# A change to a kernel

A Trainium2 kernel in raw Bass. Each change is traced through the code before it is run; then its result is given, and at the end why.

## The inputs

From the reference program:

~~~python
D_MODEL = 1024
BATCH = 1
SEQ = 1024
DEPTH = 1
CHUNK = 64
D_MIX = D_MODEL
GLA_W = D_MIX // 2
GLA_HEADS = 4
GLA_DV = GLA_W // GLA_HEADS
GLA_DK = GLA_DV // 2
GLA_QK_W = GLA_HEADS * GLA_DK
GLA_GATE_RANK = 16
GLA_GATE_TAU = 16.0
HGRN_W = D_MIX // 4
HGRN_HEADS = 4
HGRN_DV = HGRN_W // HGRN_HEADS
HGRN_DK = 64
HGRN_QK_W = HGRN_HEADS * HGRN_DK
SB_W = D_MIX - GLA_W - HGRN_W
SB_HEADS = 4
SB_DH = SB_W // SB_HEADS
SB_BLOCK = 128
IN_WIDTHS = (GLA_QK_W, GLA_QK_W, GLA_W, GLA_GATE_RANK, GLA_W,
             HGRN_QK_W, HGRN_QK_W, HGRN_W, HGRN_W,
             SB_W, SB_W, SB_W, SB_W)
D_IN = sum(IN_WIDTHS)
EPS = 1e-6
ROPE_THETA = 500000.0
Q_BLOCK = 128
A_HEADS = 8
A_KV_HEADS = 2
A_HEAD_DIM = 64
A_ROT_DIM = A_HEAD_DIM // 4
IDX_HEADS = 8
IDX_DIM = 64
IDX_ROT_DIM = IDX_DIM // 4
INDEX_TOPK_MAX = 256
B_HEADS = 8
B_Q_RANK = 256
B_KV_RANK = 128
B_NOPE_DIM = 64
B_ROPE_DIM = 32
B_V_DIM = 64
D_FF = 2816
CONV_WIDTH = 3
A_Q_W = A_HEADS * A_HEAD_DIM
def setup_inputs(seed=0):
    out = dict(first_inputs(seed))
    for name, value in second_inputs(seed + 1).items():
        if name != "x":
            out[name + "_2"] = value
    return out
def setup_inputs(seed=0):
    import zlib
    import numpy as np
    out = dict(_drawn_inputs(seed))
    spreads = {}
    factors = {'b_ada': 2.772,
     'b_gla_gate': 5.941,
     'gla_norm_w': 2.953,
     'hgrn_norm_w': 3.839,
     'norm_mix_g_2': 6.475,
     'idx_k_norm_g_2': 8.0,
     'q_a_norm_g_2': 8.0,
     'kv_a_norm_g_2': 8.0,
     'norm_ffn_g_2': 3.757,
     'conv_b_2': 7.852,
     'norm_final_g_2': 2.847}
    for name, (base, spread) in spreads.items():
        noise = np.random.default_rng([zlib.crc32(name.encode()), seed]).standard_normal(out[name].shape)
        drawn = base * np.exp(spread * noise) if base else spread * noise
        out[name] = __import__('jax').numpy.asarray(drawn.astype(out[name].dtype))
    for name, factor in factors.items():
        out[name] = (out[name] * factor).astype(out[name].dtype)
    return out
~~~

## The kernel

This version passes the check below. Parts that the changes do not touch are left out, as marked.

~~~python
import math
import numpy as np
import concourse.bass as bass
from concourse import mybir
F32 = mybir.dt.float32
F32R = mybir.dt.float32r
U32 = mybir.dt.uint32
I32 = mybir.dt.int32
ALU = mybir.AluOpType
ACT = mybir.ActivationFunctionType
AX = mybir.AxisListType
P = 128
T = 1024
NT = T // P
# ... lines 15 to 53 left out
        _, blocks, width = self.chunks[n]
# ... lines 55 to 83 left out
def plan(nc, k):
# ... lines 85 to 98 left out
    k.banks = nc.alloc_psum_tensor("banks", [P, 8, W512], F32)
    w = k.w
    cols = lambda a, lo, hi: a[:, lo:hi]
    w_in, w_in2 = k.w_in[0], k.w_in_2[0]
    k.c_qka = w.add([(0, cols(w_in, QA, VA), 512)], KB, 512)
    k.c_va = w.add([(0, cols(w_in, VA, LRA), 512)], KB, 512)
    k.c_ga = w.add([(0, cols(w_in, GA, QB), 512)], KB, 512)
    k.c_qfb = w.add([(0, cols(w_in, QB, IB), 512)], KB, 512)
    k.c_igb = w.add([(0, cols(w_in, IB, QC), 512)], KB, 512)
    k.c_qkc = w.add([(0, cols(w_in, QC, VC), 512)], KB, 512)
    k.c_vgc = w.add([(0, cols(w_in, VC, 3600), 512)], KB, 512)
    k.c_out = [w.add([(0, cols(k.w_out[0], h * 512, h * 512 + 512), 512)], KB, 512) for h in range(2)]
    k.c_aq = w.add([(0, cols(w_in2, AQ, AK), 512)], KB, 512)
    k.c_akv = w.add([(0, cols(w_in2, AK, IQ), 256)], KB, 256)
    k.c_iq = w.add([(0, cols(w_in2, IQ, IK), 512)], KB, 512)
    k.c_mix = w.add([(0, cols(w_in2, IK, GTA), GTA - IK)], KB, GTA - IK)
    k.c_gate = [w.add([(0, cols(w_in2, GTA + h * 512, GTA + h * 512 + 512), 512)], KB, 512) for h in range(4)]
    k.c_ba = w.add([(0, k.w_branch_a_2[0], D)], 4, D)
    k.c_bb = w.add([(0, k.w_branch_b_2[0], D)], 4, D)
    k.c_out2 = [w.add([(0, cols(k.w_out_2[0], h * 512, h * 512 + 512), 512)], KB, 512) for h in range(2)]
    up = k.w_up_2[0]
    k.c_up = [w.add([(0, cols(up, f * 256, f * 256 + 256), 256),
                     (256, cols(up, DFF + f * 256, DFF + f * 256 + 256), 256)], KB, 512) for f in range(FBLK // 2)]
# ... lines 122 to 124 left out
class NormTranspose:
# ... lines 126 to 166 left out
    def store(self, eng, g):
        for i in range(NT):
# ... lines 169 to 174 left out
            else:
                self.nc.scalar.activation(dst, src, ACT.Copy).then_inc(self.by_act, 1)
# ... lines 177 to 208 left out
        def _(sp):
            for h in range(2):
                sp.dma_start(x[:, 4 * h:4 * h + 4, :], xd[4 * h:4 * h + 4].rearrange("i p d -> p i d")).then_inc(x_in[h], 16)
            for n in range(4):
                sp.dma_start(ada[:, n, :, :], wd[:, n * 512:(n + 1) * 512].rearrange("(k p) n -> p k n", p=P)).then_inc(ada_in[n], 16)
            k.w.load_up_to(sp, 0)
            sp.wait_ge(norm.turned, 2 * NT)
            for n in range(2):
                sp.dma_start(k.ada_gate[:, n, :, :],
                             wd[:, (n + 4) * 512:(n + 5) * 512].rearrange("(k p) n -> p k n", p=P)).then_inc(k.ada_gate_in[n], 16)
            k.w.load_up_to(sp, 1)
# ... lines 220 to 245 left out
        def _(act):
            act.dma_start(ccol, k.c.rearrange("o (k p) -> p (o k)", p=P), allow_slow_non_contiguous=True).then_inc(vec_in, 16)
            act.dma_start(bcol, k.b_ada[0, 0:2 * D].rearrange("(k p) -> p k", p=P), allow_slow_non_contiguous=True).then_inc(vec_in, 16)
            act.dma_start(k.gate_bias[:, :], k.b_ada[0, 2 * D:3 * D].partition_broadcast(P)).then_inc(vec_in, 16)
            norm.act_stats(act, lambda e, i: e.wait_ge(x_in[i // 4], 16))
            act.wait_ge(vec_in, 48)
            nc.scalar.activation(cact, ccol, ACT.Silu).then_inc(silu_done, 1)
            norm.store(act, 0)
            act.wait_ge(cols_done, 2)
            act.wait_ge(norm.by_dve, NT)
            act.wait_ge(norm.by_act, NT)
            for b in range(0, KB, 2):
                nc.scalar.activation(k.hT[:, b, :], k.hT[:, b, :], ACT.Identity, bias=k.shiftcol[:, b:b + 1],
                                     scale=k.scalecol[:, b:b + 1]).then_inc(hmod, 1)
        @block.tensor
        def _(pe):
            pe.wait_ge(built, 1)
            norm.pe_transpose(pe)
            for n in range(4):
                pe.wait_ge(weighed.sem, KB * (n + 1))
                for j in range(4):
                    ins = nc.tensor.matmul(k.banks[:, 4, 4 * n + j:4 * n + j + 1], total[:, n, j * P:(j + 1) * P],
                                           k.ones[:, 0:1], start=True, stop=True)
                ins.then_inc(ada_mm, 1)
# ... lines 270 to 289 left out
class Projection:
# ... lines 291 to 304 left out
    def pe_jobs(self, pe, lo, hi):
        k, w = self.k, self.k.w
        src = self.src if self.src is not None else k.hT
        for j in range(lo, hi):
# ... lines 309 to 315 left out
            for b in range(KB):
# ... lines 317 to 323 left out
                else:
                    c, h = job["col"], job["half"]
# ... lines 326 to 328 left out
def feature_jobs(chunk, col, dest, how="copy", by=None):
    return [dict(chunk=chunk, kind="features", col=col, half=h, dest=dest, how=how,
# ... lines 331 to 334 left out
def products_of_parts(nc, out, a_hi, a_lo, b_hi, b_lo, start, stop):
    nc.tensor.matmul(out, a_hi, b_hi, start=start, stop=False)
    nc.tensor.matmul(out, a_hi, b_lo, start=False, stop=False)
    return nc.tensor.matmul(out, a_lo, b_hi, start=False, stop=stop)
class Parts:
# ... lines 340 to 348 left out
        _, blocks, width = self.k.w.chunks[n]
        return buf[self.chunks.index(n) % 2][:, 0:blocks * width].rearrange("p (k n) -> p k n", n=width)
    def split_act(self, act, n):
# ... lines 352 to 354 left out
        for b in range(KB):
            self.nc.scalar.activation(self.view(self.hi, n)[:, b, :], self.k.w.view(n)[:, b, :], ACT.Copy).then_inc(self.hi_done, 1)
    def split_dve(self, dve, n):
        self.k.w.wait(dve, n)
        for b in range(KB):
            dve.wait_ge(self.hi_done, KB * self.chunks.index(n) + b + 1)
            self.nc.vector.tensor_tensor(self.view(self.lo, n)[:, b, :], self.k.w.view(n)[:, b, :],
                                         self.view(self.hi, n)[:, b, :], ALU.subtract).then_inc(self.lo_done, 1)
    def product(self, pe, out, n, i, b, width):
# ... lines 364 to 370 left out
        tok = slice(i * P, (i + 1) * P)
        return products_of_parts(self.nc, out, self.h_hi[:, b, tok], self.h_lo[:, b, tok],
                                 self.view(self.hi, n)[:, b, 0:width], self.view(self.lo, n)[:, b, 0:width], b == 0, b == KB - 1)
def store_act(nc, out, src, how):
    if how == "copy":
        return nc.scalar.activation(out, src, ACT.Copy)
# ... lines 377 to 380 left out
    return nc.scalar.activation(out, src, ACT.Copy, scale=float(how))
# ... lines 382 to 385 left out
def job_out(job):
    if job["kind"] == "tokens":
        return job["dest"](job["tile"])
    return job["dest"][:, job["half"] * 512:(job["half"] + 1) * 512]
# ... lines 390 to 422 left out
def stage_gla_projection(nc, k):
# ... lines 424 to 442 left out
    with nc.Block() as block:
        @block.sync
        def _(sp):
            k.w.load_up_to(sp, k.c_qfb + 1)
        @block.gpsimd
        def _(pool):
            n = Steps(k, "pool_step2")
            c = n.mark(pool.memset(m.keep[:, :], 1.0))
            pool.wait_ge(n.sem, c)
            pool.memset(m.keep[:, :].rearrange("p (i t) -> p i t", t=P)[:, :, 0:1], 0.0).then_inc(d.sem, 1)
        d.n += 1
        @block.scalar
        def _(act):
            act.dma_start(lra_w[:, :, :], k.w_in[0][:, LRA:GA].rearrange("(k p) n -> p k n", p=P)).then_inc(vec_in, 16)
            act.dma_start(gate2[:, :], k.w_gla_gate2[0]).then_inc(vec_in, 16)
            act.dma_start(bias, k.b_gla_gate[0].rearrange("(k p) -> p k", p=P), allow_slow_non_contiguous=True).then_inc(vec_in, 16)
            act.dma_start(m.gain[:, :], k.gla_norm_w[0].partition_broadcast(P)).then_inc(vec_in, 16)
            for h in range(2):
                act.wait_ge(lra_mm, h + 1)
                nc.scalar.activation(lraT[:, h * 512:(h + 1) * 512], k.banks[0:RANK, 6 + h, :], ACT.Copy).then_inc(lra_st, 1)
            run_stores_range(nc, proj, act, "act", 0, 16)
            softplus_act(nc, act, m, a, lambda e: e.wait_ge(z_st, 4))
            run_stores_range(nc, proj, act, "act", 16, 24)
# ... lines 466 to 488 left out
        def _(dve):
# ... lines 490 to 509 left out
            for h in range(2):
                dve.wait_ge(gate_mm, h + 1)
                cols = slice(h * 512, (h + 1) * 512)
                d.mark(nc.vector.tensor_tensor(k.gate_row[:, cols], k.banks[:, 6 + h, :], k.gate_bias[:, cols], ALU.add))
# ... lines 514 to 522 left out
def stage_hgrn_projection(nc, k):
# ... lines 524 to 535 left out
    with nc.Block() as block:
        @block.sync
        def _(sp):
            k.w.load_up_to(sp, k.c_qkc + 1)
# ... lines 540 to 559 left out
        def _(pe):
            proj.pe_jobs(pe, 0, len(jobs))
        @block.vector
        def _(dve):
            run_stores_range(nc, proj, dve, "dve", 0, 8)
            dve.wait_ge(vec_in, 32)
            d.mark(nc.vector.tensor_tensor(tot, lg, lg, ALU.subtract))
# ... lines 567 to 571 left out
            d.mark(nc.vector.tensor_tensor(lb, pr, pr, ALU.subtract))
# ... lines 573 to 581 left out
            n = d.mark(nc.vector.scalar_tensor_tensor(out=m.t1[:, :, :], in0=m.t2[:, :, :], scalar=0.0, in1=m.t1[:, :, :],
                                                      op0=ALU.min, op1=ALU.subtract))
# ... lines 584 to 589 left out
def stage_gated_attention(nc, k, m, first_block):
# ... lines 591 to 612 left out
    kt_mm, kt_st, u_mm, rec, zeroed = sname("k_turned"), sname("k_stored"), sname("state_added"), sname("state_done"), sname("zeroed")
# ... lines 614 to 616 left out
    dn, an, an_o = Steps(k, f"{nm}_dve_norm"), Steps(k, f"{nm}_act_norm"), Steps(k, f"{nm}_act_out")
# ... lines 618 to 626 left out
    with nc.Block() as block:
# ... lines 628 to 653 left out
        def _(act):
# ... lines 655 to 657 left out
            def store_out(g):
                for b in range(4):
# ... lines 660 to 669 left out
                    if dv == P:
                        dst, src = O[:, 2 * b:2 * b + 2, :], bank(b).rearrange("p (i v) -> p i v", i=2)
                        nc.scalar.activation(dst, src, ACT.Copy).then_inc(o_st, 1)
                    else:
                        for i in (0, 1):
                            src = bank(b)[:, i * 256:(i + 1) * 256].rearrange("p (four f) -> p four f", f=dv)[:, 0::3, :]
                            ins = nc.scalar.activation(O[:, 2 * b + i, :].rearrange("p (h f) -> p h f", f=dv), src, ACT.Copy)
# ... lines 677 to 683 left out
            def store_turned(g):
                for b in range(nob * 2):
                    act.wait_ge(turned, nob * 2 * g + b + 1)
                    fb, half = b // 2, b % 2
                    nc.scalar.activation(k.oT[:, first_block + nob * g + fb, half * 512:(half + 1) * 512], bank(4 + b),
                                         ACT.Copy).then_inc(t_st, 1)
            for g in range(2):
# ... lines 691 to 696 left out
                act.wait_ge(zeroed, 4)
                if g:
                    act.wait_ge(level_q, 14)
                for hh in range(2):
                    nc.scalar.activation(qpad[:, hh, :], m.qT[:, g, :], ACT.Copy, scale=own[:, hh:hh + 1]).then_inc(padq, 1)
                exponential(7 * g + 1)
                for h in range(2):
                    act.wait_ge(kt_mm, 2 * g + h + 1)
                    nc.scalar.activation(ktok[:, 4 * h:4 * h + 4, :], bank(h).rearrange("p (i t) -> p i t", t=P),
                                         ACT.Copy).then_inc(kt_st, 1)
# ... lines 707 to 717 left out
        def _(pe):
            def turn_out(g):
# ... lines 720 to 722 left out
                for b in range(nob * 2):
                    fb, half = b // 2, b % 2
                    for i in range(4):
                        ins = nc.tensor.transpose(bank(4 + b)[:, i * P:(i + 1) * P], O[:, 4 * half + i, fb * P:(fb + 1) * P],
                                                  k.ident[:, :])
                    ins.then_inc(turned, 1)
            pe.wait_ge(zeroed, 4)
# ... lines 730 to 783 left out
        def _(dve):
# ... lines 785 to 797 left out
            for g in range(2):
                b3 = m.bT[:, g, :].rearrange("p (i t) -> p i t", t=P)
                V.tensor_tensor(ke[:, :].rearrange("p (i t) -> p i t", t=P),
                                b3[:, :, P - 1:P].to_broadcast([P, NT, P]), b3, ALU.subtract).then_inc(pre, 1)
                def differences(l):
# ... lines 803 to 808 left out
                    V.tensor_tensor(e[:, :, 0, :], mid, b4[:, :, 0, :], ALU.subtract).then_inc(diff, 1)
                    V.tensor_tensor(e[:, :, 1, :], b4[:, :, 1, :], mid, ALU.subtract).then_inc(diff, 1)
                def keys(l):
# ... lines 812 to 817 left out
                def pick(l):
# ... lines 819 to 822 left out
                    for half in range(2):
                        dve.wait_ge(score, 2 * (7 * g + l) + half + 1)
                        src = bank(base(s) + half).rearrange("p (hh i b h) -> p hh i b h", hh=2, i=4, h=h)
                        for hh in range(2):
                            dst = S[:, hh, 4 * half:4 * half + 4, :].rearrange("p i (b two h) -> p i b two h", two=2, h=h)
# ... lines 828 to 835 left out
                def states():
# ... lines 837 to 839 left out
                    for i in range(NT - 1):
# ... lines 841 to 843 left out
                        for hh in range(2):
                            rows = slice(64 * hh, 64 * hh + 64)
                            u = k.banks[rows, 2 + c // 512, c % 512:c % 512 + dv]
                            if i == 0:
                                ins = V.tensor_copy(ST[rows, 1, slot * hh, :], u)
                            else:
                                ins = V.scalar_tensor_tensor(out=ST[rows, i + 1, slot * hh, :], in0=ST[rows, i, slot * hh, :],
                                                             scalar=dec[rows, i:i + 1], in1=u, op0=ALU.mult, op1=ALU.add)
# ... lines 852 to 858 left out
                if g == 0:
                    for hh in range(2):
                        for rows in range(2):
                            V.memset(own[64 * rows:64 * rows + 64, hh:hh + 1], float(hh == rows)).then_inc(zeroed, 1)
# ... lines 863 to 866 left out
                keys(0)
                differences(2)
                diagonal()
                for l in range(1, 7):
                    keys(l)
# ... lines 872 to 880 left out
def stage_stick_projection(nc, k):
# ... lines 882 to 885 left out
    padded = Steps(k, "sb_keys_padded")
# ... lines 887 to 895 left out
    with nc.Block() as block:
        @block.sync
        def _(sp):
            k.w.load_up_to(sp, k.c_out[1])
        @block.gpsimd
        def _(pool):
            pool.wait_ge(proj.stored["act"], 4)
            pool.wait_ge(proj.stored["dve"], 4)
            for g in range(2):
                pad_keys(pool, k.sb_k[:, 2 * g:2 * g + 2, :], lambda rows: k.sb_kT[rows, g, :], padded)
        @block.scalar
        def _(act):
            run_stores(nc, proj, act, "act")
        @block.tensor
        def _(pe):
            proj.pe_jobs(pe, 0, len(jobs))
        @block.vector
        def _(dve):
            run_stores(nc, proj, dve, "dve")
def stage_stick_attention(nc, k):
# ... lines 916 to 919 left out
    R = p("sb_rest_product", [P, T], 216)
# ... lines 921 to 939 left out
    with nc.Block() as block:
        @block.sync
        def _(sp):
            sp.dma_start(k.xres[:, :, :], k.x[0].rearrange("(i p) d -> p i d", p=P)).then_inc(x_in, 16)
        @block.scalar
        def _(act):
# ... lines 946 to 954 left out
            for n in range(N):
# ... lines 956 to 961 left out
                nc.scalar.activation(WT[:, n % 2, 0:m, :], k.banks[:, 4, 0:m * P].rearrange("p (j t) -> p j t", t=P),
                                     ACT.Copy).then_inc(wt_act, 1)
# ... lines 964 to 1007 left out
        def _(dve):
# ... lines 1009 to 1011 left out
            def weights(n):
                w = width(n)
                a, b, r = A[:, n % 2, 0:w], B[:, n % 2, 0:w], R[:, 0:w]
# ... lines 1015 to 1030 left out
            def store(n):
                i, h = items[n]
                dve.wait_ge(pv, n + 1)
                rows = slice(64 * (h % 2), 64 * (h % 2) + 64)
                tok = slice(i * P, (i + 1) * P)
                nc.vector.tensor_tensor(k.oT[rows, 6 + h // 2, tok], k.banks[rows, 6 + n % 2, 0:P],
                                        k.sb_gT[rows, h // 2, tok], ALU.mult).then_inc(o_done, 1)
# ... lines 1038 to 1045 left out
def stage_first_output(nc, k):
# ... lines 1047 to 1066 left out
    with nc.Block() as block:
        @block.sync
        def _(sp):
            sp.wait_ge(x1_done, NT)
            sp.dma_start(k.x1_dram.rearrange("(i p) d -> p i d", p=P), x[:, :, :]).then_inc(x1_out, 16)
            k.w.load_up_to(sp, k.c_akv)
            sp.wait_ge(x1_out, 16)
        @block.gpsimd
        def _(pool):
            for i in range(NT):
                tok = slice(i * P, (i + 1) * P)
                pool.tensor_copy(o_hi[:, :, tok], k.oT[:, :, tok]).then_inc(o_rounded, 1)
            pool.wait_ge(k.x_again, 16)
            for j, job in enumerate(jobs):
                i, h = job["tile"], job["dest"]
                pool.wait_ge(proj.stored["dve"], j + 1)
                xs = x[:, i, h * 512:(h + 1) * 512]
                pool.tensor_tensor(xs, xs, tmp[:, j % 2, :], ALU.add).then_inc(added, 1)
        @block.scalar
        def _(act):
            act.dma_start(fnw[:, :], k.final_norm_w.partition_broadcast(P)).then_inc(vec_in, 16)
            act.dma_start(mixg, k.norm_mix_g_2[0].rearrange("(k p) -> p k", p=P), allow_slow_non_contiguous=True).then_inc(vec_in, 16)
            for h in range(2):
                parts.split_act(act, k.c_out[h])
            for i in range(NT):
                act.wait_ge(added, 2 * i + 2)
                nc.scalar.activation(k.hT[:, i, :], x[:, i, :], ACT.Square, accum_out=sq1[:, i:i + 1]).then_inc(summed, 1)
            act.wait_ge(d.sem, 1)
            a.mark(nc.scalar.activation(rt1, ms1, ACT.Sqrt))
            act.wait_ge(summed, NT)
            norm.act_stats(act, lambda e, i: e.wait_ge(x1_done, i + 1))
            norm.store(act, 0)
            act.wait_ge(norm.by_act, NT)
            act.wait_ge(norm.by_dve, NT)
            for b in range(KB):
                nc.scalar.activation(k.n_hi[:, b, :], k.hT[:, b, :], ACT.Copy, scale=mixg[:, b:b + 1]).then_inc(rounded, 1)
        @block.tensor
        def _(pe):
            proj.pe_jobs(pe, 0, len(jobs))
            pe.wait_ge(proj.stored["dve"], len(jobs))
            norm.pe_transpose(pe)
        @block.vector
        def _(dve):
            def rest_of_mixed(i):
                tok = slice(i * P, (i + 1) * P)
                dve.wait_ge(o_rounded, i + 1)
                nc.vector.tensor_tensor(o_lo[:, :, tok], k.oT[:, :, tok], o_hi[:, :, tok], ALU.subtract).then_inc(o_split, 1)
# ... lines 1114 to 1141 left out
            for b in range(KB):
                dve.wait_ge(rounded, b + 1)
                nc.vector.scalar_tensor_tensor(out=k.n_lo[:, b, :], in0=k.hT[:, b, :], scalar=mixg[:, b:b + 1],
                                               in1=k.n_hi[:, b, :], op0=ALU.mult, op1=ALU.subtract).then_inc(gained, 1)
def rope_dve(nc, dve, d, x1, x2, cos, sin, t):
# ... lines 1147 to 1152 left out
    d.mark(V.tensor_tensor(x1, t[0], t[1], ALU.subtract))
    return d.mark(V.tensor_tensor(x2, t[2], t[3], ALU.add))
def stage_second_projection(nc, k):
# ... lines 1156 to 1161 left out
    k.aqT, k.iqT = p("aqT", [P, 4, T], 129), p("iqT", [P, 4, T], 145)
    k.akT, k.ikT = p("akT", [P, 2, T], 161), p("ikT", [P, T], 169)
# ... lines 1164 to 1169 left out
    k.posq, k.iw = p("pos_col", [P, NT], 7), p("iw", [P, NT, 8], 7.0625)
    posi = sm[:, 200:208].bitcast(I32)
# ... lines 1172 to 1195 left out
    with nc.Block() as block:
        @block.sync
        def _(sp):
            k.w.load_up_to(sp, k.c_gate[1])
        @block.gpsimd
        def _(pool):
            for f, v in enumerate(freq):
                pool.memset(inv[:, f:f + 1], v).then_inc(pl.sem, 1)
            pool.wait_ge(proj.done, len(jobs))
            for b in range(KB):
                pool.tensor_tensor(k.hT[:, b, :], k.n_hi[:, b, :], k.n_lo[:, b, :], ALU.add).then_inc(restored, 1)
        @block.scalar
        def _(act):
            slow = dict(allow_slow_non_contiguous=True)
            act.dma_start(posi, k.positions_2[0].rearrange("(i p) -> p i", p=P), **slow).then_inc(vec_in, 16)
# ... lines 1211 to 1226 left out
            for c in range(2):
                nc.scalar.activation(ik2[:, :, c * 64:c * 64 + 64], mix[:, :, 0:64], ACT.Copy).then_inc(copies, 1)
            act.wait_ge(ready, 2)
            for g in range(2):
                for c in range(2):
                    nc.scalar.activation(ak4[:, :, g * P + c * 64:g * P + c * 64 + 64], k.akv[:, :, g * 64:(g + 1) * 64],
                                         ACT.Copy).then_inc(copies, 1)
            act.wait_ge(restored, KB)
            for i in range(NT):
                tok = slice(i * P, (i + 1) * P)
                act.wait_ge(turned, 4 * i + 1)
                nc.scalar.activation(k.aqT[:, :, tok], k.banks[:, 4 * (i % 2), :].rearrange("p (b t) -> p b t", t=P),
                                     ACT.Copy).then_inc(by_act, 1)
                act.wait_ge(turned, 4 * i + 3)
                bk = k.banks[:, 4 * (i % 2) + 2, :].rearrange("p (b t) -> p b t", t=P)
                nc.scalar.activation(k.akT[:, :, tok], bk[:, 0:2, :], ACT.Copy).then_inc(by_act, 1)
                for b in range(2):
                    nc.scalar.activation(k.cqT[:, b, tok], bk[:, 2 + b, :], ACT.Copy, scale=1.0).then_inc(by_act, 1)
# ... lines 1245 to 1273 left out
        def _(dve):
# ... lines 1275 to 1279 left out
            d.mark(V.tensor_copy(k.posq[:, :], posi))
# ... lines 1281 to 1289 left out
            d.mark(V.tensor_scalar(turns, turns, MAGIC, None, ALU.subtract))
# ... lines 1291 to 1301 left out
            parts.split_dve(dve, k.c_iq)
            run_stores_range(nc, proj, dve, "dve", 8, 16)
            parts.split_dve(dve, k.c_mix)
            run_stores_range(nc, proj, dve, "dve", 16, len(jobs))
            for e in ("act", "dve"):
                dve.wait_ge(proj.stored[e], proj.count[e])
            cols = [(c_ik, 64), (c_cq, 256), (c_ckv, P)]
            at = [0, 64, 320]
            for n, (c, w) in enumerate(cols):
                d.mark(V.tensor_tensor(sq[:, :, at[n]:at[n] + w], mix[:, :, c:c + w], mix[:, :, c:c + w], ALU.mult))
            dve.wait_ge(d.sem, d.n)
            for n, (c, w) in enumerate(cols):
                d.mark(V.tensor_reduce(ms[:, n, :], sq[:, :, at[n]:at[n] + w], AX.X, ALU.add))
            dve.wait_ge(d.sem, d.n)
            for n, (c, w) in enumerate(cols):
                ins = V.tensor_scalar(ms[:, n, :], ms[:, n, :], 1.0 / w, EPS, ALU.mult, ALU.add)
                d.mark(ins)
            dve.wait_ge(d.sem, d.n)
            V.memset(sm[:, 79:80], 0.0).then_inc(table, 1)
            dve.wait_ge(rooted, 3)
            d.mark(V.reciprocal(rs[:, :, :], rt[:, :, :]))
            dve.wait_ge(d.sem, d.n)
            for n, (c, w) in enumerate(cols):
                d.mark(V.tensor_tensor(mix[:, :, c:c + w], mix[:, :, c:c + w], rs[:, n, :].unsqueeze(2).to_broadcast([P, NT, w]),
                                       ALU.mult))
            dve.wait_ge(d.sem, d.n)
            d.mark(V.tensor_tensor(mix[:, :, 0:64], mix[:, :, 0:64], ikg[:, :].unsqueeze(1).to_broadcast([P, NT, 64]), ALU.mult))
            d.mark(V.tensor_scalar(k.iw[:, :, :], mix[:, :, c_iw:c_iw + 8], float(np.float32(8 ** -0.5)), None, ALU.mult))
            dve.wait_ge(d.sem, d.n)
            def rope(x, heads, half, f0):
                t = [t4[:, c, 0:NT * heads * half].rearrange("p (i h f) -> p i h f", i=NT, h=heads) for c in range(4)]
                tab = [a[:, :, f0:f0 + half].unsqueeze(2).to_broadcast([P, NT, heads, half]) for a in (k.cos, k.sin)]
                rope_dve(nc, dve, d, x[:, :, :, 0:half], x[:, :, :, half:2 * half], tab[0], tab[1], t)
                dve.wait_ge(d.sem, d.n)
            heads = lambda a, w: a.rearrange("p i (h f) -> p i h f", f=w)
            rope(heads(mix[:, :, 0:64], 64), 1, 8, 0)
            V.memset(sm[:, 79:80], 0.0).then_inc(ready, 1)
            dve.wait_ge(ready, 1)
            rope(heads(k.akv[:, :, 0:128], 64), 2, 8, 0)
            V.memset(sm[:, 79:80], 0.0).then_inc(ready, 1)
            rope(heads(mix[:, :, c_kr:c_kr + 32], 32), 1, 16, 8)
            rope(heads(iq[:, :, :], 64), 8, 8, 0)
            dve.wait_ge(ready, 2)
            V.memset(sm[:, 79:80], 0.0).then_inc(ready, 1)
            rope(heads(aq[:, :, :], 64), 8, 8, 0)
            dve.wait_ge(ready, 3)
            V.memset(sm[:, 79:80], 0.0).then_inc(ready, 1)
            dve.wait_ge(restored, KB)
            for i in range(NT):
                tok = slice(i * P, (i + 1) * P)
                dve.wait_ge(turned, 4 * i + 2)
                V.tensor_copy(k.iqT[:, :, tok], k.banks[:, 4 * (i % 2) + 1, :].rearrange("p (b t) -> p b t", t=P)).then_inc(by_dve, 1)
                dve.wait_ge(turned, 4 * i + 4)
                bk = k.banks[:, 4 * (i % 2) + 3, :]
                V.tensor_copy(k.ikT[:, tok], bk[:, 0:P]).then_inc(by_dve, 1)
                V.tensor_scalar(k.ckvT[:, tok], bk[:, P:2 * P], kvg[:, 0:1], None, ALU.mult).then_inc(by_dve, 1)
                V.tensor_copy(k.krT[64:96, tok], bk[64:96, 2 * P:3 * P]).then_inc(by_dve, 1)
            dve.wait_ge(by_act, 4 * NT)
            for b in range(2):
                d.mark(V.tensor_scalar(k.cqT[:, b, :], k.cqT[:, b, :], qg[:, b:b + 1], None, ALU.mult))
def pad_keys(pool, out, keys, padded):
    for half in range(2):
        own, other = slice(64 * half, 64 * half + 64), slice(64 - 64 * half, 128 - 64 * half)
        pool.wait_ge(padded.sem, padded.mark(pool.memset(out[other, half, :], 0.0)))
        pool.wait_ge(padded.sem, padded.mark(pool.tensor_copy(out[own, half, :], keys(own))))
def stage_index_scores(nc, k):
# ... lines 1368 to 1408 stand in the diff
            for i in range(NT):
# ... lines 1410 to 1421 stand in the diff
    V = nc.vector
    SPLIT = 4
    BIG = 3e38
    junk = p("count_scratch", [P, 2, T], 96)
    junk_act = p("sign_scratch", [P, T], 104)
    Q, RK = (p(n, [P, T], at) for n, at in (("equal", 108), ("rank", 112)))
    G = p("excluded", [P, 2, T], 161)
    stage = p("gate_stage", [P, 4, 512], 116)
    ints = p("threshold_bits", [P, 4, NT], 6.25, I32)
    best, cand, took = (ints[:, c, :] for c in range(3))
    thr = best.bitcast(F32)
    cnt = k.small[:, 216:224]
    left = k.small[:, 224:232]
    least = k.small[:, 240:248]
    jobs = []
    for c in range(16):
        jobs += feature_jobs(k.c_gate[c // 4], (c % 4) * P, None, "sigmoid", "act")
    proj = Projection(nc, k, "gates", jobs)
    d = Steps(k, "select_dve")
    cs = Steps(k, "select_count")
    tried, signs = k.sem("candidate"), k.sem("signs_summed")
    padded = Steps(k, "sparse_keys_padded")
    k.ak_pad = p("sparse_keys_padded", [P, 4, T], 145)
    left_out, biased = k.sem("left_out"), k.sem("bias_done")
    gate_out = [k.sem(f"gate_out_{i}") for i in range(4)]
    with nc.Block() as block:
        @block.sync
        def _(sp):
            for j, job in enumerate(jobs):
                if j % 8 == 0:
                    k.w.load_up_to(sp, k.c_gate[0] + j // 8 + 1)
                sp.wait_ge(proj.stored["act"], j + 1)
                sp.dma_start(k.gate_dram[j // 2, :, (j % 2) * 512:(j % 2 + 1) * 512], stage[:, j % 4, :]).then_inc(gate_out[j % 4], 16)
            k.w.load_up_to(sp, k.c_bb)
            for g in gate_out:
                sp.wait_ge(g, 16 * len(jobs) // 4)
        @block.gpsimd
        def _(pool):
            for g in range(2):
                pad_keys(pool, k.ak_pad[:, 2 * g:2 * g + 2, :], lambda rows: k.akT[rows, g, :], padded)
        @block.scalar
        def _(act):
            def gate(j):
                act.wait_ge(proj.done, j + 1)
                if j >= 4:
                    act.wait_ge(gate_out[j % 4], 16 * (j // 4))
                nc.scalar.activation(stage[:, j % 4, :], proj.bank(j), ACT.Sigmoid).then_inc(proj.stored["act"], 1)
            for bit in range(32):
                act.wait_ge(tried, bit + 1)
                for i in range(SPLIT, NT):
                    if bit or i > SPLIT:
                        act.wait_ge(signs, (NT - SPLIT) * bit + i - SPLIT)
                    nc.scalar.activation(junk_act[:, :], k.isc[:, i, :], ACT.Sign, scale=-1.0, bias=cand.bitcast(F32)[:, i:i + 1],
                                         accum_out=cnt[:, i:i + 1]).then_inc(signs, 1)
                for j in range(4 * bit // 5, 4 * (bit + 1) // 5):
                    gate(j)
            for j in range(4 * 32 // 5, len(jobs) - 3):
                gate(j)
            for i in range(NT):
                if i < 3:
                    gate(len(jobs) - 3 + i)
                act.wait_ge(left_out, i + 1)
                nc.scalar.activation(k.isc[:, i, :], G[:, i % 2, :], ACT.Copy, scale=MASKED).then_inc(biased, 1)
        @block.tensor
        def _(pe):
            proj.pe_jobs(pe, 0, len(jobs))
        @block.vector
        def _(dve):
# ... lines 1490 to 1493 left out
            for n, bit in enumerate(range(31, -1, -1)):
# ... lines 1495 to 1499 left out
                for i in range(SPLIT):
                    if cs.n >= 2:
                        dve.wait_ge(cs.sem, cs.n - 1)
                    cs.mark(V.tensor_scalar(junk[:, i % 2, :], k.isc[:, i, :], cand.bitcast(F32)[:, i:i + 1], 0.0, ALU.is_ge, ALU.add,
# ... lines 1504 to 1508 left out
                if n == 0:
                    step(V.tensor_scalar(best, took, 1.0, None, ALU.subtract))
                else:
                    step(V.copy_predicated(best, took.bitcast(U32), cand))
            for i in range(SPLIT, NT):
                x, t = k.isc[:, i, :], thr[:, i:i + 1]
# ... lines 1515 to 1518 left out
            step(V.copy_predicated(best[:, SPLIT:NT], took[:, SPLIT:NT].bitcast(U32), least[:, SPLIT:NT].bitcast(I32)))
            step(V.tensor_scalar(thr, thr, MASKED / 2, None, ALU.max))
            dve.wait_ge(padded.sem, 8)
            for i in range(NT):
                x, t, c = k.isc[:, i, :], thr[:, i:i + 1], i % 2
# ... lines 1524 to 1534 left out
def attention(nc, k, name, q, kk, v, bias, scale, oT, at, at_turned):
# ... lines 1536 to 1541 left out
    low = p(f"{name}_minus_max", [P, NT * 8], at + 28)
# ... lines 1543 to 1550 left out
    pair = lambda n: k.banks[:, 2 * (n % 2):2 * (n % 2) + 2, :].rearrange("p b c -> p (b c)")
    turned_at = lambda n: ET[(n // 2) % 2][:, n % 2, :, :]
    def act_program(act):
# ... lines 1554 to 1559 left out
        def store_spread(i):
# ... lines 1561 to 1563 left out
            nc.scalar.activation(spread[:, i % 2, :], k.banks[:, 7, :], ACT.Copy).then_inc(sp_st, 1)
        softmax(0)
        for n, (i, h) in enumerate(items):
# ... lines 1567 to 1571 left out
            nc.scalar.activation(turned_at(n)[:, 0:4, :], k.banks[:, 4, :].rearrange("p (j t) -> p j t", t=P),
                                 ACT.Copy).then_inc(t_act, 1)
# ... lines 1574 to 1576 left out
    def pe_program(pe):
        def scores(n):
# ... lines 1579 to 1581 left out
            for c in range(2):
                ins = nc.tensor.matmul(pair(n)[:, c * 512:(c + 1) * 512], q(h, i), kk(h, c), start=True, stop=True)
# ... lines 1584 to 1625 left out
    def dve_program(dve):
        def logits(n):
# ... lines 1628 to 1631 left out
            nc.vector.tensor_tensor_reduce(L[:, n % 2, :], pair(n), bias(dve, i), -scale, -MASKED, ALU.add, ALU.min,
# ... lines 1633 to 1660 left out
def stage_sparse_attention(nc, k):
    k.oaT = k.place("sparse_oT", [P, 4, T], 72)
    act_p, pe_p, dve_p, _ = attention(
# ... lines 1664 to 1667 left out
        lambda dve, i: k.isc[:, i, :], 1.0, k.oaT, 96, (40, 48))
# ... lines 1669 to 1672 left out
def stage_latent_projection(nc, k):
# ... lines 1674 to 1686 left out
    with nc.Block() as block:
        @block.sync
        def _(sp):
            sp.dma_start(wuq[:, :, :], k.w_uq_2[0].rearrange("(k p) h f -> p k (h f)", p=P)).then_inc(w_in, 16)
            sp.dma_start(wuk[:, :], k.w_uk_2[0].rearrange("r h f -> r (h f)")).then_inc(w_in, 16)
            sp.dma_start(wuv[:, :], k.w_uv_2[0].rearrange("r h f -> r (h f)")).then_inc(w_in, 16)
# ... lines 1693 to 1700 left out
        def _(pool):
            for h in range(8):
                pool.tensor_copy(k.kf[64:96, h, :], k.krT[64:96, :]).then_inc(kr, 1)
        @block.scalar
        def _(act):
            for n in range(0, len(jobs), 2):
                out, src = dest(n)
                act.wait_ge(mm, n + 1)
                nc.scalar.activation(out, src, ACT.Copy).then_inc(st_a, 1)
            for i in range(NT):
                for b in range(0, 2):
                    if b == 0:
                        act.wait_ge(turned, 2 * i + 1)
                        nc.scalar.activation(k.qf[0:96, 0:4, i * P:(i + 1) * P],
                                             k.banks[0:96, 2 * (i % 2), :].rearrange("p (h t) -> p h t", t=P), ACT.Copy).then_inc(q_a, 1)
# ... lines 1716 to 1783 left out
        def _(pool):
            for i in range(NT):
                if i >= 2:
                    pool.wait_ge(logit, 8 * (i - 1))
                pool.tensor_scalar(pen[:, i % 2, :], k.posrow[:, :], k.posq[:, i:i + 1], MASKED, ALU.is_gt,
                                   ALU.mult).then_inc(made, 1)
# ... lines 1790 to 1792 left out
def stage_merge(nc, k):
# ... lines 1794 to 1815 left out
    with nc.Block() as block:
        @block.sync
        def _(sp):
            for n in range(KB):
                if n >= 2:
                    sp.wait_ge(st_a, 2 * (n - 1))
                    sp.wait_ge(st_b, 2 * (n - 1))
                for br in range(2):
                    sp.dma_start(gates[:, 2 * (n % 2) + br, :], ga(8 * br + n)).then_inc(g_in[n % 2], 16)
                if n == 0:
                    sp.dma_start(k.h2[:, :, :], k.x1_dram.rearrange("(i p) d -> p i d", p=P)).then_inc(x1_in, 16)
            k.w.load_up_to(sp, k.c_up[1])
            for i in range(NT):
                sp.wait_ge(proj.stored["dve"], 2 * i + 2)
                sp.dma_start(k.h2_dram[i * P:(i + 1) * P, :], k.h2[:, i, :]).then_inc(h2_out, 16)
            sp.wait_ge(h2_out, 16 * NT)
        @block.gpsimd
        def _(pool):
            for n in range(16):
                pool.wait_ge(st_a, n + 1)
                pool.wait_ge(st_b, n + 1)
                pool.tensor_tensor(mT[:, n // 2, (n % 2) * 512:(n % 2 + 1) * 512], pa[:, n % 2, :], pb[:, n % 2, :],
                                   ALU.add).then_inc(merged, 1)
        @block.scalar
        def _(act):
            act.dma_start(ffng, k.norm_ffn_g_2[0].rearrange("(k p) -> p k", p=P), allow_slow_non_contiguous=True).then_inc(vec_in, 16)
            for n in range(16):
                act.wait_ge(merged, n + 1)
                nc.scalar.activation(m_hi[:, n // 2, (n % 2) * 512:(n % 2 + 1) * 512],
                                     mT[:, n // 2, (n % 2) * 512:(n % 2 + 1) * 512], ACT.Copy).then_inc(m_rounded, 1)
# ... lines 1846 to 1856 left out
            for b in range(KB):
                nc.scalar.activation(k.h_hi[:, b, :], k.hT[:, b, :], ACT.Copy, scale=ffng[:, b:b + 1]).then_inc(rounded, 1)
# ... lines 1859 to 1877 left out
        def _(dve):
            def rest_of_merged(n):
                cols = slice((n % 2) * 512, (n % 2 + 1) * 512)
                dve.wait_ge(m_rounded, n + 1)
                nc.vector.tensor_tensor(m_lo[:, n // 2, cols], mT[:, n // 2, cols], m_hi[:, n // 2, cols],
                                        ALU.subtract).then_inc(m_split, 1)
# ... lines 1884 to 1910 left out
            for b in range(KB):
                dve.wait_ge(rounded, b + 1)
                nc.vector.scalar_tensor_tensor(out=k.h_lo[:, b, :], in0=k.hT[:, b, :], scalar=ffng[:, b:b + 1],
                                               in1=k.h_hi[:, b, :], op0=ALU.mult, op1=ALU.subtract).then_inc(gained, 1)
def stage_ffn_up(nc, k):
# ... lines 1916 to 1928 left out
    pair = lambda n: k.banks[:, 2 * (n % 4):2 * (n % 4) + 2, :].rearrange("p b c -> p (b c)")
# ... lines 1930 to 1933 left out
    with nc.Block() as block:
        @block.sync
        def _(sp):
            k.w.load_up_to(sp, k.c_down[0][1])
        @block.gpsimd
        def _(pool):
            for f in range(FBLK):
                pool.wait_ge(gate, f + 1)
                pool.wait_ge(y2, 2 * f + 2)
                b = 2 * (f % 2)
                pool.tensor_tensor(k.act[:, f, :], Y[:, b, :], Y[:, b + 1, :], ALU.mult).then_inc(out, 1)
        @block.scalar
        def _(act):
# ... lines 1947 to 1950 left out
            def round_weights(n):
# ... lines 1952 to 1956 left out
                nc.scalar.activation(w_hi[n % 2][:, :, :], weights(n), ACT.Copy).then_inc(hi_done, 1)
# ... lines 1958 to 1960 left out
            for n in range(N + 2):
                if n < N:
# ... lines 1963 to 1968 left out
                    nc.scalar.activation(Y[:, 2 * (f % 2) + v, :], pair(n), ACT.Identity, bias=cb[:, c:c + 1],
# ... lines 1970 to 1975 left out
        def _(pe):
            for n in range(N):
                pe.wait_ge(lo_done, n + 1)
                if n >= 4:
                    pe.wait_ge(y2, n - 3)
                for h in range(2):
                    tok = slice(h * 512, (h + 1) * 512)
                    for b in range(KB):
                        ins = products_of_parts(nc, pair(n)[:, tok], w_hi[n % 2][:, b, :], w_lo[n % 2][:, b, :],
                                                k.h_hi[:, b, tok], k.h_lo[:, b, tok], b == 0, b == KB - 1)
                ins.then_inc(mm, 1)
        @block.vector
        def _(dve):
            def rest_of_weights(n):
# ... lines 1990 to 1995 left out
                nc.vector.tensor_tensor(w_lo[n % 2][:, :, :], weights(n), w_hi[n % 2][:, :, :], ALU.subtract).then_inc(lo_done, 1)
# ... lines 1997 to 1999 left out
            for n in range(N):
# ... lines 2001 to 2005 left out
                nc.vector.scalar_tensor_tensor(out=y[:, 1:T], in0=pair(n)[:, 0:T - 1], scalar=cw[:, 1, c:c + 1],
                                               in1=y[:, 1:T], op0=ALU.mult, op1=ALU.add).then_inc(y1, 1)
                dve.wait_ge(y1, n + 1)
                nc.vector.scalar_tensor_tensor(out=y[:, 2:T], in0=pair(n)[:, 0:T - 2], scalar=cw[:, 0, c:c + 1],
                                               in1=y[:, 2:T], op0=ALU.mult, op1=ALU.add).then_inc(y2, 1)
def stage_ffn_down(nc, k):
# ... lines 2012 to 2026 left out
    with nc.Block() as block:
        @block.sync
        def _(sp):
            sp.dma_start(x[:, :, :], k.h2_dram.rearrange("(i p) d -> p i d", p=P)).then_inc(h2_in, 16)
            k.w.load_up_to(sp, k.c_down[1][2])
            for i in range(NT):
                sp.wait_ge(fin, i + 1)
                sp.dma_start(k.out[0, i * P:(i + 1) * P, :], x[:, i, :]).then_inc(out, 16)
            sp.wait_ge(out, 16 * NT)
        @block.gpsimd
        def _(pool):
            for t, (h, f) in enumerate(steps):
                chunk = k.c_down[h][f // 8]
                k.w.wait(pool, chunk)
                if t >= 2:
                    pool.wait_ge(used, t - 1)
                w = k.w.view(chunk)[:, f % 8, :]
                pool.tensor_copy(w_hi[:, t % 2, :], w).then_inc(whi_done, 1)
                pool.wait_ge(whi_done, t + 1)
                pool.tensor_tensor(w_lo[:, t % 2, :], w, w_hi[:, t % 2, :], ALU.subtract).then_inc(wlo_done, 1)
        @block.scalar
        def _(act):
            act.dma_start(row[:, :], k.norm_final_g_2.partition_broadcast(P)).then_inc(vec_in, 16)
            for t, (h, f) in enumerate(steps):
                if t >= 2:
                    act.wait_ge(used, t - 1)
                nc.scalar.activation(a_hi[:, t % 2, :], k.act[:, f, :], ACT.Copy).then_inc(ahi_done, 1)
            for i in range(NT):
                act.wait_ge(added, NT + i + 1)
                nc.scalar.activation(k.hT[:, i, :], x[:, i, :], ACT.Square, accum_out=sq[:, i:i + 1]).then_inc(summed, 1)
                act.wait_ge(mean_s, i + 1)
                nc.scalar.activation(rt[:, i:i + 1], ms[:, i:i + 1], ACT.Sqrt).then_inc(root_s, 1)
        @block.tensor
        def _(pe):
            for t, (h, f) in enumerate(steps):
                pe.wait_ge(alo_done, t + 1)
                pe.wait_ge(wlo_done, t + 1)
                for i in range(NT):
                    if h and f == 0:
                        pe.wait_ge(added, i + 1)
                    tok = slice(i * P, (i + 1) * P)
                    ins = products_of_parts(nc, k.banks[:, i, :], a_hi[:, t % 2, tok], a_lo[:, t % 2, tok],
                                            w_hi[:, t % 2, :], w_lo[:, t % 2, :], f == 0, f == FBLK - 1)
                    if f == FBLK - 1 and i < NT - 1:
                        ins.then_inc(done, 1)
                ins.then_inc(used, 1)
        @block.vector
        def _(dve):
# ... lines 2075 to 2089 left out
            for t, (h, f) in enumerate(steps):
# ... lines 2091 to 2093 left out
                nc.vector.tensor_tensor(a_lo[:, t % 2, :], k.act[:, f, :], a_hi[:, t % 2, :], ALU.subtract).then_inc(alo_done, 1)
# ... lines 2095 to 2193 left out
~~~

## The check

Each version is built for the chip and then run in the instruction-level simulator with its race detector on. The run must end, and the outputs must be finite and agree with the reference within bounds. A version can fail by a data race, a semaphore race, a deadlock, NaN or inf, wrong values, a read of memory that it has not written, or a refusal by the build. The simulator fills memory that was never written with NaN and refuses most reads of bytes that still belong to an earlier tile.

## Change 1, to the kernel above

~~~diff
--- before.py
+++ after.py
@@ -1368,41 +1368,65 @@
     p = k.place
     k.isc = p("index_scores", [P, NT, T], 189)
     k.posrow = p("pos_row", [P, T], 125)
-    R = p("index_relu", [P, 3, T], 96)
-    posi = p("pos_row_int", [P, T], 108, I32)
-    keys = p("index_keys_padded", [P, 2, T], 112)
+    R = p("index_relu", [P, 2, T], 96)
+    posi = p("pos_row_int", [P, T], 120, I32)
+    k_hi, k_lo = p("index_keys_hi", [P, 2, T], 112, F32R), p("index_keys_lo", [P, 2, T], 104, F32R)
+    q_hi, q_lo = p("index_queries_hi", [P, 4, T], 72, F32R), p("index_queries_lo", [P, 4, T], 145, F32R)
     s = lambda n: k.sem("idx_" + n)
-    padded, zeroed = s("padded"), s("zeroed")
     pos_in, mm, relu, base, acc = s("pos_in"), s("product"), s("relu"), s("base"), s("sum")
+    zeroed, keys_hi, keys_lo, queries_hi, queries_lo = (s(n) for n in ("zeroed", "keys_hi", "keys_lo", "queries_hi", "queries_lo"))
     items = [(i, h) for i in range(NT) for h in range(8)]
     pair = lambda n: k.banks[:, 2 * (n % 4):2 * (n % 4) + 2, :].rearrange("p b c -> p (b c)")
     with nc.Block() as block:
+        @block.gpsimd
+        def _(pool):
+            for c in range(2):
+                for part in (k_hi, k_lo):
+                    pool.memset(part[64 - 64 * c:128 - 64 * c, c, :], 0.0).then_inc(zeroed, 1)
         @block.scalar
         def _(act):
-            for half in range(2):
-                rows = slice(64 * half, 64 * half + 64)
-                nc.scalar.activation(keys[rows, half, :], k.ikT[rows, :], ACT.Copy).then_inc(padded, 1)
             act.dma_start(posi[:, :], k.positions_2[0].partition_broadcast(P)).then_inc(pos_in, 16)
+            def round_queries(i):
+                tok = slice(i * P, (i + 1) * P)
+                nc.scalar.activation(q_hi[:, :, tok], k.iqT[:, :, tok], ACT.Copy).then_inc(queries_hi, 1)
+            round_queries(0)
+            for c in range(2):
+                rows = slice(64 * c, 64 * c + 64)
+                nc.scalar.activation(k_hi[rows, c, :], k.ikT[rows, :], ACT.Copy).then_inc(keys_hi, 1)
             for n, (i, h) in enumerate(items):
+                if h == 0 and i + 1 < NT:
+                    round_queries(i + 1)
                 act.wait_ge(mm, n + 1)
-                if n >= 3:
-                    act.wait_ge(acc, n - 2)
-                nc.scalar.activation(R[:, n % 3, :], pair(n), ACT.Relu).then_inc(relu, 1)
+                if n >= 2:
+                    act.wait_ge(acc, n - 1)
+                nc.scalar.activation(R[:, n % 2, :], pair(n), ACT.Relu).then_inc(relu, 1)
         @block.tensor
         def _(pe):
-            pe.wait_ge(padded, 2)
-            pe.wait_ge(zeroed, 2)
+            pe.wait_ge(zeroed, 4)
             for n, (i, h) in enumerate(items):
+                if n < 2:
+                    pe.wait_ge(keys_lo, n + 1)
+                if h == 0:
+                    pe.wait_ge(queries_lo, i + 1)
                 if n >= 4:
                     pe.wait_ge(relu, n - 3)
+                tok = slice(i * P, (i + 1) * P)
                 for c in range(2):
-                    ins = nc.tensor.matmul(pair(n)[:, c * 512:(c + 1) * 512], k.iqT[:, h // 2, i * P:(i + 1) * P],
-                                           keys[:, h % 2, c * 512:(c + 1) * 512], start=True, stop=True)
+                    cols = slice(c * 512, (c + 1) * 512)
+                    ins = products_of_parts(nc, pair(n)[:, cols], q_hi[:, h // 2, tok], q_lo[:, h // 2, tok],
+                                            k_hi[:, h % 2, cols], k_lo[:, h % 2, cols], True, True)
                 ins.then_inc(mm, 1)
         @block.vector
         def _(dve):
-            for half in range(2):
-                nc.vector.memset(keys[64 - 64 * half:128 - 64 * half, half, :], 0.0).then_inc(zeroed, 1)
+            def rest_of_queries(i):
+                tok = slice(i * P, (i + 1) * P)
+                dve.wait_ge(queries_hi, i + 1)
+                nc.vector.tensor_tensor(q_lo[:, :, tok], k.iqT[:, :, tok], q_hi[:, :, tok], ALU.subtract).then_inc(queries_lo, 1)
+            rest_of_queries(0)
+            for c in range(2):
+                rows = slice(64 * c, 64 * c + 64)
+                dve.wait_ge(keys_hi, c + 1)
+                nc.vector.tensor_tensor(k_lo[rows, c, :], k.ikT[rows, :], k_hi[rows, c, :], ALU.subtract).then_inc(keys_lo, 1)
             dve.wait_ge(pos_in, 16)
             nc.vector.tensor_copy(k.posrow[:, :], posi[:, :]).then_inc(base, 1)
             dve.wait_ge(base, 1)
@@ -1410,12 +1434,14 @@
                 nc.vector.tensor_scalar(k.isc[:, i, :], k.posrow[:, :], k.posq[:, i:i + 1], MASKED, ALU.is_gt,
                                         ALU.mult).then_inc(base, 1)
             for n, (i, h) in enumerate(items):
+                if h == 0 and i + 1 < NT:
+                    rest_of_queries(i + 1)
                 dve.wait_ge(relu, n + 1)
                 if h == 0:
                     dve.wait_ge(base, i + 2)
                 else:
                     dve.wait_ge(acc, n)
-                nc.vector.scalar_tensor_tensor(out=k.isc[:, i, :], in0=R[:, n % 3, :], scalar=k.iw[:, i, h:h + 1],
+                nc.vector.scalar_tensor_tensor(out=k.isc[:, i, :], in0=R[:, n % 2, :], scalar=k.iw[:, i, h:h + 1],
                                                in1=k.isc[:, i, :], op0=ALU.mult, op1=ALU.add).then_inc(acc, 1)
 def stage_select(nc, k):
     p = k.place
~~~

### Trace

1. The hunks, in order.
- Placements: `R` goes from `[P, 3, T]` to `[P, 2, T]` at 96. `posi` moves from 108 to 120. `keys` goes. New: `k_hi` at 112, `k_lo` at 104, `q_hi` at 72, `q_lo` at 145, all F32R.
- Semaphores: `padded` goes; `zeroed`, `keys_hi`, `keys_lo`, `queries_hi`, `queries_lo` are declared.
- GpSimd: a new program of four memsets.
- ScalarE: rounds queries and keys; the ring index on `R` becomes `n % 2` and the wait becomes `acc, n - 1`.
- TensorE: three products per half instead of one, with waits on `zeroed`, `keys_lo`, `queries_lo`.
- VectorE: its memsets go, `rest_of_queries` and the `k_lo` subtraction arrive, and `R` is read at `n % 2`.

2. Placement, counting in KiB per partition. `R` takes 2*1024*4 bytes, so 96 to 104. `k_lo` is 104 to 112, `k_hi` 112 to 120, `posi` 120 to 124, `k.posrow` 125 to 129. None overlap. The old range was 96 to 120, so the new ground is 120 to 124 and 72 to 88. In the next stage `gate_stage` occupies 116 to 124, so nothing that must outlive that stage lies in 120 to 124. For 72 to 88, `sparse_oT` later uses exactly that range, while `cqT`, `ckvT` and `krT` must survive until the latent projection; those cannot sit there. What remains open is `k.hT` and the loaded gate weights, both needed by the gates in `stage_select`. Their placements are in left-out lines. The attention stage takes `at_turned` 40 and 48 and `oaT` 72, which fits `hT` below 72, but that is not proof.

3. Does `q_lo` at 145 destroy live data? `k.iqT` is `[P, 4, T]` at 145, the same 145 to 161, so `q_lo` is the same bytes in the same layout. `rest_of_queries(i)` computes `q_lo[:, :, tok]` from `k.iqT[:, :, tok]` minus `q_hi[:, :, tok]`: every element reads and writes its own address. The Trainium skill's VectorE page warns about partially overlapping operands in 2-port modes; here the overlap is exact, and `tensor_tensor` has no 2-port mode. The other reader of `iqT` is `round_queries`. For tile i it is ordered ahead by `dve.wait_ge(queries_hi, i + 1)`. For i+1 the columns are disjoint: tile 0 writes 0 to 127 while the activation reads 128 to 255. TensorE no longer reads `iqT`. The next user of the bytes is `ak_pad`, in a later stage.

4. Could two names over the same bytes be refused? In the passing `stage_select`, `G` is placed at 161 over `k.akT`, and `pad_keys` then reads `k.akT` in that same stage, before `dve.wait_ge(padded.sem, 8)` lets `G` be written. Placement therefore does not revoke an older name; what matters is the order of byte writes, settled in step 3.

5. Are all bytes of the key operands written before the first matmul? For c=0 the memset covers partitions 64 to 127 of slot 0; for c=1, partitions 0 to 63 of slot 1; each for `k_hi` and `k_lo`, four increments, matching `pe.wait_ge(zeroed, 4)`. ScalarE writes `k_hi[0:64, 0]` and `k_hi[64:128, 1]`; VectorE writes the same rows of `k_lo` after `keys_hi` reaches c+1. TensorE at n=0 uses `h % 2 = 0` and waits for `keys_lo` 1; n=1 uses slot 1 and waits for 2. `keys_lo` implies `keys_hi` through VectorE's wait. For n=2 onward both slots are ready. The halves written by GpSimd and ScalarE never meet.

6. Queries. TensorE waits for `queries_lo, i + 1` at each h=0: n=0 needs 1, n=8 needs 2, n=56 needs 8. VectorE produces 1 up front, then i+2 at the head of each tile up to i=6: eight in total. ScalarE increments `queries_hi` 1 up front and 7 in the loop, also eight. All increments of one semaphore come from one FIFO engine, so no count can be met by the wrong one.

7. Deadlock at the start? ScalarE issues `round_queries(0)`, two key copies and `round_queries(1)` with no wait. VectorE makes `q_lo` tile 0, both `k_lo`, waits for the DMA, builds `base`, then `rest_of_queries(1)` needs `queries_hi` 2, already issued. In the middle, n=32 (i=4): ScalarE reaches `round_queries(5)` after finishing relu 31, which needed `acc` 30. VectorE at n=32 waits for `queries_hi` 6 after issuing acc 32, so ScalarE is never held by it. TensorE at n=40 needs `queries_lo` 6, provided at VectorE's n=32. No cycle. At n=56, `i + 1 < NT` is false on both engines.

8. `R` with two slots: relu n=2 overwrites slot 0, read by accumulation 0; `acc, n - 1` is 1, exactly that read. At n=63 the wait is 62, so accumulation 61 is complete and slot 1 is free. VectorE reads `R[:, n % 2, :]` after `relu, n + 1`. The indices agree.

9. PSUM. `pair(n)` covers banks 2*(n%4) and the next. TensorE at n=4 waits for `relu` 1 before refilling banks 0 and 1; n=63 waits for 60, relu 59 having used the same pair. Each half is one bank. `products_of_parts(..., True, True)` gives start only on the first product and stop only on the last, so the second and third accumulate. The next half clears only its own bank. `mm` is attached to the last matmul, and matmuls complete in order.

10. Operands. Stationary is `[128, 128]`, moving `[128, 512]`, both F32R, as `products_of_parts` already takes in other stages. The SBUF inputs of each subtraction share their start partition: 0, or 64 for c=1. GpSimd touches only SBUF. A memset into an F32R tensor is new among the printed lines; the Trainium skill does not say it is barred, and zero needs no rounding. This stays a small build risk.

11. Values. The sum drops only lo times lo, far below the hi products, and the index query projection already went through `Parts`. Selection near the threshold could move for a rare near-tie, as any fp32 reordering could. `posi` is read after `pos_in` 16; the `base` counts are unchanged. The removed waits on `padded` had no other user here. Three more semaphores are held; the total cannot be formed.

12. Weighing: no fault is found in printed lines. The riskiest new access is the in-place write of `q_lo` over `k.iqT`, closed by `dve.wait_ge(queries_hi, i + 1)` and the disjoint `tok` slices. Residual doubt is over 72 to 88, and the F32R memset. The forecast is that the version passes.

Verdict before the run: it passes the check (chance of passing: 80 in 100).

### Result

The version was refused by the build.

~~~text
AssertionError: memset: ap has dtype dt.float32r, which MEMSET cannot write (the compiler back end fails NEFF generation with NCC_IXCG864, an ISA check); memset a float32 bitcast of the access pattern instead, ap.bitcast(dt.float32), which fills it with the constant's float32 bits (a float32r matmul truncates the low 12 mantissa bits of whatever the tile holds)
  line 2217, in kernel: build(nc, views)
  line 2186, in build: stage_index_scores(nc, k)
  line 1381, in stage_index_scores: @block.gpsimd
  line 1385, in _: pool.memset(part[64 - 64 * c:128 - 64 * c, c, :], 0.0).then_inc(zeroed, 1)
~~~

## Trying a fix

Steps 10 and 12 left the F32R memset open as a build risk, and the message settles it: MEMSET cannot write `dt.float32r`, at line 1385, where `part` is `k_hi` or `k_lo`, both placed as F32R. The repair must write the same zero bytes through a float32 bitcast.

~~~diff
--- before.py
+++ after.py
@@ -1383,5 +1383,5 @@
             for c in range(2):
                 for part in (k_hi, k_lo):
-                    pool.memset(part[64 - 64 * c:128 - 64 * c, c, :], 0.0).then_inc(zeroed, 1)
+                    pool.memset(part[64 - 64 * c:128 - 64 * c, c, :].bitcast(F32), 0.0).then_inc(zeroed, 1)
         @block.scalar
         def _(act):
~~~

The bitcast keeps addresses, shape and the four increments of `zeroed`, and float32 zero has the same bits under F32R, so the refusal at line 1385 goes. It is the only memset into an F32R tile among the printed lines. What remains is what the refusal could hide: the bytes of `q_hi` at 72 to 88, whose neighbours are placed in left-out lines, and the in-place write of `q_lo` over `k.iqT`. Passing is likely. Chance of passing: 77 in 100.

The patched version passed the check.

The run confirms that the refusal is gone and that nothing it hid fails this check; the patched version was not run on a chip. The patch cures the fault and gives up no overlap or part of the change. "must write the same zero bytes through a float32 bitcast" is too strong: a zero-scaled `ACT.Copy` on ScalarE, an instruction that already writes `k_hi`, is another possible place, untested.

## Why change 1 failed

The rule comes from the message: a memset's output dtype has to be one that the instruction can write, whatever constant it fills with. Before the change, the cleared tile was `keys = p("index_keys_padded", [P, 2, T], 112)`, placed with no dtype argument. The default dtype stands in left-out lines, but VectorE's memset of that tile was accepted.

On a chip. The build refuses this version, so no program exists and nothing reaches a chip.

The trace in hindsight. Step 10 reached the right line and let it go: "zero needs no rounding. This stays a small build risk." It answered a question about output dtype with one about numeric value.

The printed code gave a warning. No placement printed before the change is marked `F32R`, so step 10's "both F32R, as `products_of_parts` already takes in other stages" rests on left-out lines. The writers of rounded parts printed there are copies and subtractions, different instructions from a memset. Knowledge of the builder's MEMSET rule would have settled the case without a run.

The recounts in steps 5, 6 and 8 hold: four `zeroed` increments, eight on each query semaphore, `acc` 62 at n=63. The patched version keeps those counts, and its pass supports them in the simulator, as well as the in-place `q_lo` of step 3 and the 72 to 88 range left open in step 2. Step 12 inherited the weak closing of step 10, and its forecast is false: the build refused the very memset that it left as doubt.

To carry over. When a change gives a buffer the dtype float32r, list every instruction that writes it and check each output dtype. A memset of such a buffer has to go through a bitcast to a dtype that MEMSET can write, such as the float32 that the message names, even when the constant is zero.
